# A change to a kernel

A Trainium2 kernel in raw Bass. Each change is traced through the code before it is run; then its result is given, and at the end why.

## The inputs

From the reference program:

~~~python
D_MODEL = 1024
BATCH = 1
SEQ = 512
DEPTH = 2
DEC_BATCH = 8
DEC_SEQ = 4
PAST_LEN = 1024
PAGE_SIZE = 128
N_META = 16
N_MIXERS = 2
N_MLA_LAYERS = (DEPTH + 1) // 2
N_LRU_LAYERS = DEPTH // 2
N_HEADS = 16
Q_LORA = 384
KV_LORA = 256
QK_NOPE = 64
QK_ROPE = 32
V_HEAD = 64
ROPE_THETA = 10000.0
ATTN_SCALE = (QK_NOPE + QK_ROPE) ** -0.5
Q_BLOCK = 128
LRU_WIDTH = D_MODEL
LRU_BLOCKS = 8
LRU_BLOCK = LRU_WIDTH // LRU_BLOCKS
CONV_W = 4
LRU_C = 8.0
D_FF = ((8 * D_MODEL + 3 * 256 - 1) // (3 * 256)) * 256
ALPHA = (2 * DEPTH) ** 0.25
BETA = (8 * DEPTH) ** -0.25
NORM_EPS = 1e-5
kernel_name = 'hybrid_mla_rglru_decoder_step'
~~~

The reference program's inputs, by name, type and shape:

~~~text
x_prompt: float32 [1, 512, 1024]
x_sample: float32 [8, 4, 1024]
cache_latent: float32 [1, 80, 128, 256]
cache_krope: float32 [1, 80, 128, 32]
page_table: int32 [8, 8]
state_lru_h: float32 [1, 8, 1024]
state_conv: float32 [1, 8, 3, 1024]
meta_tokens: float32 [16, 1024]
mla_w_in: float32 [1, 1024, 672]
mla_q_norm: float32 [1, 384]
mla_w_q_up: float32 [1, 384, 1536]
mla_kv_norm: float32 [1, 256]
mla_w_uk: float32 [1, 256, 16, 64]
mla_w_uv: float32 [1, 256, 16, 64]
mla_w_o: float32 [1, 1024, 1024]
lru_w_in: float32 [1, 1024, 2048]
lru_conv_w: float32 [1, 4, 1024]
lru_conv_b: float32 [1, 1024]
lru_w_a: float32 [1, 8, 128, 128]
lru_b_a: float32 [1, 1024]
lru_w_i: float32 [1, 8, 128, 128]
lru_b_i: float32 [1, 1024]
lru_lambda: float32 [1, 1024]
lru_w_o: float32 [1, 1024, 1024]
ffn_w_gu: float32 [2, 1024, 5632]
ffn_w_down: float32 [2, 2816, 1024]
ln_g: float32 [2, 2, 1024]
ln_b: float32 [2, 2, 1024]
~~~

## The kernel

This version passes the check below. Parts that the changes do not touch are left out, as marked.

~~~python
from contextlib import ExitStack
import numpy as np
import concourse.bass as bass
from concourse import mybir
F32 = mybir.dt.float32
F32R = mybir.dt.float32r
BF16 = mybir.dt.bfloat16
I32 = mybir.dt.int32
ALU = mybir.AluOpType
ACT = mybir.ActivationFunctionType
AX = mybir.AxisListType
P = 128
D = 1024
KD = D // P
SEQ, META = 512, 16
NP = SEQ + META
B, TS = 8, 4
NS = B * TS
T = NP + NS
TH = T // 2
HEADS, NOPE, ROPE, VH = 16, 64, 32, 64
QL_R, KV_R = 384, 256
KQ, KC = QL_R // P, KV_R // P
# ... lines 24 to 32 left out
EPS = 1e-5
# ... lines 34 to 36 left out
PR_AT = (0, 128, 384, 768, 1280, 1808)
XR = T // 5
# ... lines 39 to 41 left out
V_CB, V_BA, V_BI, V_LAM, V_QN, V_KN = 96, 104, 112, 120, 128, 131
NV = 133
# ... lines 44 to 51 left out
W_D = KD * 2 * P
# ... lines 53 to 76 left out
def trunk(nc, x_prompt, x_sample, cache_latent, cache_krope, page_table, state_lru_h, state_conv, meta_tokens,
# ... lines 78 to 83 left out
    with ExitStack() as ctx:
# ... lines 85 to 91 left out
        def area(at, end):
            pos = [at]
            def put(name, shape, dt=F32):
                t, pos[0] = place(name, shape, dt, pos[0])
                assert pos[0] <= end, (name, pos[0], end)
                return t
            put.at = lambda: pos[0]
            return put
        xT = sb("xT", [P, KD, T])
        xh = sb("xh", [P, KD, T], F32R)
        xl = sb("xl", [P, KD, T], F32R)
        raw = [sb(f"raw{s}", [P, W_MAX]) for s in range(2)]
        ident = sb("ident", [P, P])
# ... lines 105 to 108 left out
        vec = sb("vec", [P, NV])
# ... lines 110 to 112 left out
        stT = sb("stT", [P, KD, 32])
        stat = sb("stat", [P, 2, T])
        ring_at = top[0]
        wh = [sb(f"wh{s}", [P, W_MAX], F32R) for s in range(2)]
        wl = [sb(f"wl{s}", [P, W_MAX], F32R) for s in range(2)]
        ring_end = top[0]
        reg = top[0]
        LIMIT = nc.sbuf_top
        put = area(reg, LIMIT)
        z = put("z", [P, KQ + KC, T])
        krs = put("krs", [P, T])
        trig = put("trig", [P, T])
        pages = put("pages", [1, B * PAGES], I32)
        wuv = put("wuv", [P, KC, HEADS * VH])
        wq = [put(f"wq{s}", [P, KQ, P]) for s in range(2)]
        wuk = put("wuk", [P, KC, P])
# ... lines 129 to 136 stand in the diff
        late_at = reg + 50000
        qlat = put("qlat", [P, KC, B, HEADS, TS])
        qrot = put("qrot", [P, B, HEADS, TS])
        wukT = [put(f"wukT{s}", [NOPE, KV_R]) for s in range(2)]
        mx = put("mx", [P, 2])
        rsum = put("rsum", [P, 4])
        Ctok = [put(f"Ctok{s}", [P, PAGES, KV_R + 2 * ROPE]) for s in range(2)]
        Ctok.append(area(heads_at, LIMIT)("Ctok2", [P, PAGES, KV_R + 2 * ROPE]))
        OL = put("OL", [P, KC, HEADS, B, TS])
        put = area(LIMIT - 28672, LIMIT)
        xin = put("xin", [XR, 5, D])
        prow = put("prow", [P, 2, P])
# ... lines 149 to 156 stand in the diff
        PT = put("PT", [P, 4, NP])
        PT4 = put("PT4", [META, META])
        put = area(ring_at, ring_at + 4 * W_MAX)
        CT = put("CT", [P, KC, PAST])
        qs = [put(f"qs{s}", [P, KC, ROWS]) for s in range(3)]
        qrs = [put(f"qrs{s}", [P, ROWS]) for s in range(3)]
        PTn = put("PTn", [NS, ROWS])
        put = area(ring_at + 8 * W_MAX, ring_at + 12 * W_MAX)
        CTR = put("CTR", [P, PAST])
        Ps = put("Ps", [P, PAST + NS])
        PTs = put("PTs", [P, PAGES, ROWS])
        put = area(reg, LIMIT)
# ... lines 169 to 175 left out
        put = area(reg, LIMIT)
# ... lines 177 to 192 left out
        put = area(LIMIT - 4160, LIMIT)
        hrow = put("hrow", [36, D])
        put = area(reg, LIMIT)
        yrow = [put(f"yrow{s}", [P, D]) for s in range(2)]
        ps = ctx.enter_context(nc.psum_tensor("ps", [P, 8 * 512], F32))
        def pair(j, lo=0, hi=P):
            return ps[lo:hi, 1024 * j:1024 * j + 1024].rearrange("p (h c) -> p h c", h=2)[:, :, 0:TH]
        def halves(ap):
            return ap.rearrange("p (h c) -> p h c", h=2)
        def samples_of(t):
            return t[:, UP:UL].rearrange("p (b s) -> p b s", b=B)[:, :, 0:TS]
        def sem(name):
            return ctx.enter_context(nc.semaphore(name))
        raw_in = [sem("raw_in0"), sem("raw_in1")]
        hi_ok, lo_ok = sem("hi_ok"), sem("lo_ok")
        t0_ok, t1_ok = sem("t0_ok"), sem("t1_ok")
        f0_ok, f1_ok = sem("f0_ok"), sem("f1_ok")
# ... lines 210 to 216 stand in the diff
            "z_sq", "z_ms", "z_eps", "z_root", "z_inv", "z_ok", "kr_step", "k_rope"))
        s_lt, s_lte, s_lout = sem("lat_turned"), sem("lat_read"), [sem(f"lat_out{s}") for s in range(3)]
        s_v, s_ve, s_vd = sem("v_sum"), sem("v_act"), sem("v_dve")
        wq_in, wuk_in = [sem("wq_in0"), sem("wq_in1")], sem("wuk_in")
        wq_sw, v_cp, q_sum, q_act, q_dve, q_rot = (sem(n) for n in ("wq_sw", "v_cp", "q_sum", "q_act", "q_dve", "q_rot"))
        k_sum, k_act, k_dve = sem("k_sum"), sem("k_act"), sem("k_dve")
        wt_sum, wt_rd, ql_sum, ql_rd = (sem(n) for n in ("wt_sum", "wt_rd", "ql_sum", "ql_rd"))
        sc_sum, sc_max, sc_exp, sc_inv, sc_nrm, pt_sum, pt_rd = (sem(n) for n in (
            "sc_sum", "sc_max", "sc_exp", "sc_inv", "sc_nrm", "pt_sum", "pt_rd"))
        o_sum, o_hi, o_lo = sem("o_sum"), sem("o_hi"), sem("o_lo")
        pg_in = [sem(f"pg_in{s}") for s in range(3)]
        d_q, d_fill, d_fa, d_fd, d_s, d_max, d_exp, d_inv, d_nrm = (sem(n) for n in (
            "d_q", "d_fill", "d_fa", "d_fd", "d_s", "d_max", "d_exp", "d_inv", "d_nrm"))
        d_pt, d_pa, d_pd, d_o, d_oa, d_od, d_v, d_vh, d_vl = (sem(n) for n in (
            "d_pt", "d_pa", "d_pd", "d_o", "d_oa", "d_od", "d_v", "d_vh", "d_vl"))
        n_acc, n_mean, n_dev, n_sq, n_var, n_eps, n_root, n_inv = (sem(n) for n in (
            "n_acc", "n_mean", "n_dev", "n_sq", "n_var", "n_eps", "n_root", "n_inv"))
        n_ssq, n_rest, n_rcp, n_rsq, n_ctr, n_ctrp = (sem(n) for n in ("n_ssq", "n_rest", "n_rcp", "n_rsq", "n_ctr", "n_ctrp"))
        n_t, n_hi, n_lo, n_x = (sem(n) for n in ("n_t", "n_hi", "n_lo", "n_x"))
        m_h, m_l = sem("m_h"), sem("m_l")
        r_pad, r_x0, r_cv, r_xh, r_xl, r_g, r_ge, r_ix, r_a, r_th, r_a2, r_v, r_sq = (
            sem("r_" + n) for n in "pad x0 cv xh xl g ge ix a th a2 v sq".split())
        r_u, r_sm, r_s, r_s2, r_y, r_yh, r_yl, r_hc, r_hh, r_z, r_t, r_te = (
            sem("r_" + n) for n in "u sm s s2 y yh yl hc hh z t te".split())
        r_out = sem("r_out")
        y_t, y_a, y_d, y_out = sem("y_t"), sem("y_a"), sem("y_d"), [sem("y_out0"), sem("y_out1")]
# ... lines 243 to 246 left out
        @block.sync
        def _(sp):
            def slot_free(c):
                if above_zero(c - 1):
                    sp.wait_ge(lo_ok, c - 1)
            def load(w, cols, c, u):
                slot_free(c)
                K_, W_ = w
# ... lines 255 to 270 stand in the diff
                sp.dma_start(prow[r:r + n, 0, :], a).then_inc(in_par, 16)
            for a, r, n in ((lru_conv_b, V_CB, 8), (lru_b_a, V_BA, 8), (lru_b_i, V_BI, 8), (lru_lambda, V_LAM, 8),
                            (mla_q_norm, V_QN, KQ), (mla_kv_norm, V_KN, KC)):
                sp.dma_start(prow[r - 96:r - 96 + n, 1, :],
                             a[0].rearrange("(k p) -> k p", p=P)).then_inc(in_par, 16)
            sp.dma_start(srow[0:24, :], state_conv[0].rearrange("b j d -> (b j) d")).then_inc(in_st, 16)
            sp.dma_start(srow[24:32, :], state_lru_h[0]).then_inc(in_st, 16)
            sp.dma_start(cst[:, 0:P], c_mask).then_inc(in_cst, 16)
            sp.dma_start(cst[:, P:P + B * NS], c_smask).then_inc(in_cst, 16)
            sp.dma_start(trig[:], c_trig).then_inc(in_att, 16)
            sp.dma_start(wuv[:], mla_w_uv[0].rearrange("(k p) h v -> p k (h v)", p=P)).then_inc(in_att, 16)
# ... lines 282 to 284 left out
            for d0, s0, n in ((0, 512, 160), (160, 656, 16), (176, 640, 16), (192, 0, 64)):
                sp.dma_start(last[:, :, d0:d0 + n], win[:, :, s0:s0 + n]).then_inc(raw_in[0], 16)
# ... lines 287 to 295 left out
            def sample_pages(b, u, used=None):
# ... lines 297 to 300 left out
                for n, page in enumerate(numbers):
                    sp.dma_start(Ctok[u][:, n:n + 1, 0:KV_R],
                                 cache_latent[0, bass.ds(page, 1)].rearrange("a p c -> p a c")).then_inc(pg_in[u], 16)
                    sp.dma_start(Ctok[u][:, n, KV_R:KV_R + 2 * ROPE].rearrange("p (a c) -> p a c", a=2),
                                 cache_krope[0, bass.ds(page, 1)].rearrange("a p c -> p a c").broadcast_to(
                                     [P, 2, ROPE])).then_inc(pg_in[u], 16)
            sp.wait_ge(s_xt, KD)
            sp.wait_ge(s_pt_, 2)
            sp.wait_ge(s_stt, 1)
            sp.wait_ge(s_cb, 3)
            sp.wait_ge(s_par, 26)
# ... lines 312 to 332 left out
            def load_gu(layer, half, c, j, q, u):
# ... lines 334 to 337 left out
                for k0, k1 in ((0, 4), (4, 8)):
                    sp.dma_start(view[:, k0:k1, 0:P], gu[:, k0:k1, bass.ds(col, P)]).then_inc(raw_in[u], 16)
                    sp.dma_start(view[:, k0:k1, P:2 * P], gu[:, k0:k1, bass.ds(col + FF, P)]).then_inc(raw_in[u], 16)
            def ffn(base, layer):
                for half in range(2):
                    b0 = base + 15 * half
# ... lines 344 to 362 left out
            for t in range(5):
# ... lines 364 to 367 left out
                else:
                    sp.dma_start(y_sample.rearrange("b t d -> (b t) d"), yrow[0][0:NS, :]).then_inc(y_out[0], 16)
# ... lines 370 to 372 left out
        def _(pe):
            def dense(jp, u, K_, W_, col, rh, rl, done, first=None):
                hi = wh[u][:, 0:K_ * W_].rearrange("p (k n) -> p k n", k=K_)
                lo = wl[u][:, 0:K_ * W_].rearrange("p (k n) -> p k n", k=K_)
                for k in range(K_):
                    if first is not None:
                        first(k)
                    for n, (w, x) in enumerate(((hi, rh), (hi, rl), (lo, rh))):
                        for h in range(2):
                            mm = pe.matmul(ps[:, 1024 * jp + 512 * h:1024 * jp + 512 * h + TH], w[:, k, col:col + P],
# ... lines 383 to 395 stand in the diff
                            for h in range(2):
                                mm = pe.matmul(ps[:, 1024 * jp + 512 * h:1024 * jp + 512 * h + TH],
                                               w[:, k, jp * P:jp * P + P], x[:, k, h * TH:(h + 1) * TH],
                                               start=(k == 0 and i == 0), stop=(k == KD - 1 and i == 2))
                        if k == KD - 1:
                            mm.then_inc((t0_ok, done1)[jp], 1)
            def chunk(c, u, K_, W_, rh, rl, first=None):
                pe.wait_ge(lo_ok, c + 1)
                if above_zero(c):
                    pe.wait_ge(f0_ok, c)
                dense(0, u, K_, W_, 0, rh, rl, t0_ok, first)
                if above_zero(c):
                    pe.wait_ge(f1_ok, c)
                dense(1, u, K_, W_, P, rh, rl, t1_ok)
# ... lines 410 to 414 left out
            def last_chunks(c, us, K_, rh, rl, n):
                pe.wait_ge(lo_ok, c + 1)
                pe.wait_ge(f0_ok, c)
# ... lines 418 to 420 left out
                pe.wait_ge(f1_ok, c)
                dense(1, us[0], K_, 256, P, rh, rl, t1_ok)
                pe.wait_ge(lo_ok, c + 2)
                pe.wait_ge(f0_ok, c + 1)
                dense(0, us[1], K_, 256, 0, rh, rl, t0_ok)
                def beside(k):
                    if k == K_ - 2:
                        pe.wait_ge(n_acc, EARLY * (n + 1))
                        pe.wait_ge(f0_ok, c + 2)
# ... lines 430 to 433 left out
                pe.wait_ge(f1_ok, c + 1)
                dense(1, us[1], K_, 256, P, rh, rl, t1_ok, beside)
                pe.wait_ge(n_ssq, 5 * (n + 1))
                total(3072, 0, ssq, True, False)
                pe.wait_ge(n_sq, KD * n + 7)
                total(3072, 0, sq[0], False, False)
                pe.wait_ge(n_dev, KD * n + 8)
                total(0, 0, xT[:, 7, :], False, True).then_inc(n_rest, 1)
# ... lines 442 to 493 stand in the diff
                for h in range(2):
                    if g >= 6:
                        pe.wait_ge(s_ve if g % 2 == 0 else s_vd, (g - 6) // 2 + 1)
                    bank = 512 * (2 + g % 6)
                    for k in range(KC):
                        mm = pe.matmul(ps[0:n, bank:bank + 512], z[:, KQ + k, kt * P:kt * P + n],
# ... lines 500 to 505 stand in the diff
                    pe.wait_ge(o_lo, (p - 1) * 2)
                for h in range(2):
                    for k in range(KC):
                        mm = pe.matmul(ps[:, 512 * (6 + h):512 * (6 + h) + NP // 2], wuk[:, k, :],
                                       z[:, KQ + k, h * (NP // 2):(h + 1) * (NP // 2)], start=(k == 0), stop=(k == KC - 1))
                mm.then_inc(k_sum, 1)
            def queries(h, u, n):
                if n == 0:
# ... lines 514 to 519 left out
            def scores(h, u, i):
                n = P if i < 4 else META
                bank = 512 * (2 + i % 2)
# ... lines 523 to 534 left out
            def turn(h, u, i):
# ... lines 536 to 539 left out
                bank = 512 * (4 + i % 2)
                for j in range(i + 1):
                    kk = P if j < 4 else META
                    m = P if j == 0 else n
                    at = PR_AT[i] + j * P
# ... lines 545 to 547 left out
            def outputs(h, u):
# ... lines 549 to 553 left out
                for j in range(5):
                    kk = P if j < 4 else META
                    for half in range(2):
# ... lines 557 to 560 left out
                        at = 512 * (6 + half) + q0 - half * hp
# ... lines 562 to 599 left out
            pe.wait_ge(s_lte, 6)
            for n in range(2):
                queries(0, 0, n)
            pe.wait_ge(s_ve, 5)
# ... lines 604 to 615 left out
            def fill(n, u, f):
                at = (0, 2, 4, 1, 3, 5).index(f)
# ... lines 618 to 620 left out
                bank = 512 * (4 + at % 2)
# ... lines 622 to 642 left out
            def sample_turn(b):
# ... lines 644 to 650 left out
                pe.transpose(ps[0:NS, 3584:3584 + ROWS], Ps[0:ROWS, PAST:PAST + NS], ident[0:ROWS, 0:ROWS]).then_inc(d_pt, 1)
            def sample_out(b, u):
# ... lines 653 to 656 left out
                for k in range(KC):
                    at = (1536, 3712)[k]
# ... lines 659 to 695 left out
            for h in range(HEADS):
                for k in range(KC):
                    mm = pe.matmul(ps[64 * (h % 2):64 * (h % 2) + VH, NS * (h // 2):NS * (h // 2 + 1)],
                                   wuv[:, k, VH * h:VH * (h + 1)], OL[:, k, h, :, :].rearrange("p b t -> p (b t)"),
                                   start=(k == 0), stop=(k == KC - 1))
            mm.then_inc(d_v, 1)
            pe.wait_ge(d_vl, 1)
            for c in (C_WO, C_WO + 1):
                chunk(c, c % 2, KD, 256, xh, xl)
            last_chunks(C_WO + 2, (C_WO % 2, 1 - C_WO % 2), KD, xh, xl, 0)
            def ffn(base, layer, n):
# ... lines 707 to 713 stand in the diff
                    body = lambda c, j, q, u: chunk(c, u, FH, 256, hh, hl)
                    if half == 0:
                        chunk_loop(pe, b0 + FH, 4, body, tail=0)
                    else:
                        c = b0 + FH
                        for j in range(2):
                            chunk(c + j, (c + j) % 2, FH, 256, hh, hl)
                        last_chunks(c + 2, (c % 2, 1 - c % 2), FH, hh, hl, n + 1)
# ... lines 722 to 728 stand in the diff
                    dense(0, u, KD, 256, 0, xh, xl, t0_ok)
                    pe.wait_ge(f1_ok, c)
                    dense(1, u, KD, 256, P, xh, xl, r_g)
                pe.wait_ge(r_xl, j + 1)
                pe.wait_ge(r_ge, j * 2)
                for g in range(2):
                    for n, (w, x) in enumerate(((wh[u], xch), (wh[u], xcl), (wl[u], xch))):
                        for h in range(2):
                            at = 1024 * (2 + g) + 512 * h
                            mm = pe.matmul(ps[:, at:at + TH], w[:, W_D + g * P:W_D + (g + 1) * P],
                                           x[:, h * TH:(h + 1) * TH], start=(n == 0), stop=(n == 2))
                mm.then_inc(t1_ok, 1)
# ... lines 741 to 753 left out
            for t in range(5):
                n = P if t < 4 else NS
                t0 = META + P * t
# ... lines 757 to 761 left out
                for k in range(KD):
                    at = 1024 * (t % 2) + k * P
# ... lines 764 to 766 left out
        def _(act):
            def split(c, q, u, w):
                act.wait_ge(raw_in[u], q * 64 + 64)
                if above_zero(c - 1):
                    act.wait_ge(t1_ok, c - 1)
                act.activation(wh[u][:, 0:w], raw[u][:, 0:w], ACT.Copy).then_inc(hi_ok, 1)
            def split_next(c, q, u, w):
                if isinstance(c, int):
# ... lines 775 to 814 stand in the diff
                act.wait_ge(sc_max, h * 5 + (i + 1))
                act.activation(Pr[u][0:n, PR_AT[i]:PR_AT[i] + w], ps[0:n, 512 * (2 + i % 2):512 * (2 + i % 2) + w],
                               ACT.Exp, bias=mx[0:n, i % 2:i % 2 + 1],
                               accum_out=rsum[0:n, i % 2:i % 2 + 1]).then_inc(sc_exp, 1)
            def read_pt(h, i):
                n = P if i < 4 else META
                m = min(i + 1, 4)
                bank = 512 * (4 + i % 2)
                act.wait_ge(pt_sum, h * 5 + (i + 1))
                act.activation(PT[:, 0:m, P * i:P * i + n],
                               ps[:, bank:bank + m * n].rearrange("p (j q) -> p j q", j=m), ACT.Copy).then_inc(pt_rd, 1)
                if i == 4:
                    act.activation(PT4[:], ps[0:META, bank + 4 * n:bank + 5 * n], ACT.Copy).then_inc(pt_rd, 1)
            def read_k(p):
                act.wait_ge(k_sum, p + 1)
                act.activation(K[0][0:NOPE, :].rearrange("p (h c) -> p h c", h=2), pair(3, 0, 64)[:, :, 0:NP // 2],
                               ACT.Copy).then_inc(k_act, 1)
            def read_q(h, u):
# ... lines 833 to 835 left out
                act.activation(halves(Q[u][0:NOPE, :]), pair(0, 0, 64), ACT.Copy, scale=SCALE).then_inc(q_act, 1)
            def outputs_hi(h, p, u):
                act.wait_ge(o_sum, h + 1)
                dst = xh[64 * u:64 * u + 64, bass.ds(p, 1), 0:NP].rearrange("p a (h c) -> p (a h) c", h=2)
                act.activation(dst, pair(3, 64 * u, 64 * u + 64)[:, :, 0:NP // 2], ACT.Copy).then_inc(o_hi, 1)
# ... lines 841 to 869 left out
            def fills(n, parts):
                for at in parts:
                    f = {0: 0, 1: 2, 2: 4}[at]
                    act.wait_ge(d_fill, n * 6 + (at + 1))
                    half = slice(512 * (f % 2), 512 * (f % 2) + 512)
                    dst = CT[:, f // 2, half] if f < 4 else CTR[64:P, half]
                    bank = 512 * (4 + at % 2)
                    act.activation(dst, ps[P - dst.shape[0]:P, bank:bank + 512], ACT.Copy).then_inc(d_fa, 1)
            def turned(b):
                act.wait_ge(d_pt, b + 1)
                act.activation(PTs[:].rearrange("p j r -> p (j r)"), ps[:, 3072:3584], ACT.Copy).then_inc(d_pa, 1)
            def latent_out(b):
                act.wait_ge(d_o, b + 1)
                act.activation(OL[:, 0, :, bass.ds(b, 1), :].rearrange("p h a t -> p h (a t)"),
                               ps[:, 1536:1536 + ROWS].rearrange("p (h t) -> p h t", t=TS), ACT.Copy).then_inc(d_oa, 1)
# ... lines 885 to 904 left out
            act.activation(xh[:, :, NP:T], ps[:, 0:KD * NS].rearrange("p (k t) -> p k t", k=KD), ACT.Copy).then_inc(d_vh, 1)
            def square(n, k):
# ... lines 907 to 909 left out
                act.activation((sq[k % 2] if k else ssq)[:], xT[:, k, :], ACT.Square).then_inc(n_sq, 1)
# ... lines 911 to 922 left out
            def norm(n, final=False):
                act.wait_ge(n_rest, n + 1)
                act.activation(halves(acc[:]), pair(0), ACT.Copy).then_inc(n_rcp, 1)
                act.activation(halves(stat[:, 1, :]), pair(0), ACT.Square).then_inc(n_rsq, 1)
                act.wait_ge(n_eps, n + 1)
                act.activation(stat[:, 1, :], stat[:, 0, :], ACT.Sqrt).then_inc(n_root, 1)
                for k in range(KD):
                    act.wait_ge(n_t, KD * n + k + 1)
                    bias = vec[:, V_B + KD * n + k:V_B + KD * n + k + 1]
                    dst = xT if final else xh
                    act.activation(dst[:, k, :], xT[:, k, :], ACT.Identity, bias=bias).then_inc(n_hi, 1)
            def up(base, layer, half, c, j, q, u):
                split_next(c, q, u, W_D)
                act.wait_ge(t0_ok, c + 1)
                act.activation(halves(sg[u][:]), pair(0), ACT.Silu).then_inc(f0_ok, 1)
                act.wait_ge(f1_ok, c + 1)
                act.activation(hh[:, bass.ds(j, 1), :].rearrange("p a t -> p (a t)"), ht[u][:], ACT.Copy).then_inc(m_h, 1)
            def ffn(base, layer):
                for half in range(2):
                    b0 = base + 15 * half
# ... lines 943 to 952 left out
            def gates(c, j, u):
                act.wait_ge(t1_ok, c + 1)
# ... lines 955 to 962 left out
            def scale_of_input(j, u):
                act.wait_ge(r_v, j + 1)
                act.activation(th[u][:], th[u][:], ACT.Sqrt, scale=0.25).then_inc(r_sq, 1)
            def lru(c, j, q, u):
# ... lines 967 to 969 left out
                act.wait_ge(t0_ok, c + 1)
# ... lines 971 to 975 left out
                act.activation(U[u][:, UP:UL].rearrange("p (b s) -> p b s", b=B)[:, :, 3:7],
                               ps[:, 512 + NP - TH:512 + TH].rearrange("p (b s) -> p b s", b=B),
                               ACT.Copy).then_inc(f0_ok, 1)
                act.wait_ge(f0_ok, c + 1)
# ... lines 980 to 982 left out
                act.activation(xc[:, 0:UL - 3], U[u][:, 0:UL - 3], ACT.Identity, scale=col(vec, V_CW, j),
                               bias=col(vec, V_CB, j)).then_inc(r_x0, 1)
# ... lines 985 to 987 left out
                act.wait_ge(t1_ok, c)
                act.activation(xch[:, 0:NP], xc[:, 0:NP], ACT.Copy)
                act.activation(xch[:, NP:T].rearrange("p (b s) -> p b s", b=B),
                               samples_of(xc), ACT.Copy).then_inc(r_xh, 1)
                act.wait_ge(r_g, j + 1)
                if above_zero(j - 1):
                    act.wait_ge(r_yl, j - 1)
                act.activation(halves(gel[u][:]), pair(1), ACT.Gelu_apprx_tanh).then_inc(f1_ok, 1)
# ... lines 996 to 999 left out
            act.activation(hrow[:, 0:512], ps[0:36, 2048:2560], ACT.Copy).then_inc(r_te, 1)
# ... lines 1001 to 1004 left out
            for t in range(5):
# ... lines 1006 to 1009 left out
                act.activation(yrow[t % 2][0:n, 0:512], ps[0:n, 1024 * (t % 2):1024 * (t % 2) + 512],
                               ACT.Copy).then_inc(y_a, 1)
        @block.vector
        def _(dve):
            def split(c, u, w):
                dve.wait_ge(hi_ok, c + 1)
                dve.tensor_tensor(wl[u][:, 0:w], raw[u][:, 0:w], wh[u][:, 0:w].bitcast(F32),
                                  ALU.subtract).then_inc(lo_ok, 1)
            def split_next(c, u, w):
                if isinstance(c, int):
                    split(c + 1, (c + 1) % 2, chunk_cols(c + 1))
                else:
# ... lines 1022 to 1042 stand in the diff
                ins.then_inc(s_par, 1)
                dve.wait_ge(s_par, steps[0])
            lam = vec[:, V_LAM:V_LAM + KD]
            neg, y, s2, ser, den, sv = (spt[:, n, :] for n in range(6))
# ... lines 1047 to 1053 stand in the diff
            step(dve.tensor_tensor(sv, sv, y, ALU.mult))
            step(dve.tensor_tensor(s2, sv, sv, ALU.mult))
            step(dve.tensor_scalar(ser, s2, 1.0 / 17, 1.0 / 15, ALU.mult, ALU.add))
            for d in (13, 11, 9, 7, 5, 3, 1):
                step(dve.tensor_tensor(ser, ser, s2, ALU.mult))
                step(dve.tensor_scalar(ser, ser, 1.0 / d, None, ALU.add))
            step(dve.tensor_tensor(ser, ser, sv, ALU.mult))
            step(dve.tensor_scalar(s2, lam, -1.0, 0.0, ALU.mult, ALU.max))
            step(dve.scalar_tensor_tensor(s2, ser, 2.0, s2, ALU.mult, ALU.add))
# ... lines 1063 to 1092 stand in the diff
                n = P if kt < 4 else META
                dve.wait_ge(s_v, g + 1)
                bank = 512 * (2 + g % 6)
                dve.tensor_copy(V[0:n, kt, h * 512:(h + 1) * 512], ps[0:n, bank:bank + 512]).then_inc(s_vd, 1)
            def top_score(h, i):
                n = P if i < 4 else META
                w = P * i + n
                dve.wait_ge(sc_sum, h * 5 + (i + 1))
                dve.tensor_reduce(mx[0:n, i % 2:i % 2 + 1], ps[0:n, 512 * (2 + i % 2):512 * (2 + i % 2) + w], AX.X,
                                  ALU.max, negate=True).then_inc(sc_max, 1)
            def normalise(h, u, i):
                n = P if i < 4 else META
                w = P * i + n
                dve.wait_ge(sc_exp, h * 5 + (i + 1))
                dve.reciprocal(rsum[0:n, 2 + i % 2:3 + i % 2], rsum[0:n, i % 2:i % 2 + 1]).then_inc(sc_inv, 1)
                dve.wait_ge(sc_inv, h * 5 + (i + 1))
                p = Pr[u][0:n, PR_AT[i]:PR_AT[i] + w]
                dve.tensor_scalar(p, p, rsum[0:n, 2 + i % 2:3 + i % 2], None, ALU.mult).then_inc(sc_nrm, 1)
            def read_k(p):
                dve.wait_ge(k_sum, p + 1)
                dve.tensor_copy(K[1][0:NOPE, :].rearrange("p (h c) -> p h c", h=2),
                                pair(3, 64, P)[:, :, 0:NP // 2]).then_inc(k_dve, 1)
            def read_q(h, u):
# ... lines 1116 to 1118 left out
                dve.tensor_tensor(halves(Q[u][64:P, :]), pair(0, 64, P), halves(trig[64:P, :]), ALU.mult).then_inc(q_dve, 1)
            def outputs_lo(h, p, u):
                dve.wait_ge(o_hi, h + 1)
                rows = slice(64 * u, 64 * u + 64)
                dst = xl[rows, bass.ds(p, 1), 0:NP].rearrange("p a (h c) -> p (a h) c", h=2)
# ... lines 1124 to 1126 left out
            def head(p, u, first=False):
                h, v = p * 2 + u, 1 - u
                last = isinstance(h, int) and h == HEADS - 1
                for i in range(5):
# ... lines 1131 to 1133 left out
                    if i == 2:
                        dve.wait_ge(ql_sum, h + 1)
                        for k in range(KC):
                            dst = qlat[:, k, :, bass.ds(h, 1), :].rearrange("p b a t -> p b (a t)")
# ... lines 1138 to 1157 left out
            def fills(n, parts):
                for at in parts:
                    f = {3: 1, 4: 3, 5: 5}[at]
                    dve.wait_ge(d_fill, n * 6 + (at + 1))
                    half = slice(512 * (f % 2), 512 * (f % 2) + 512)
                    dst = CT[:, f // 2, half] if f < 4 else CTR[64:P, half]
                    bank = 512 * (4 + at % 2)
                    dve.tensor_copy(dst, ps[P - dst.shape[0]:P, bank:bank + 512]).then_inc(d_fd, 1)
            def turned(b):
                dve.wait_ge(d_pt, b + 1)
                dve.tensor_copy(PTn[:], ps[0:NS, 3584:3584 + ROWS]).then_inc(d_pd, 1)
# ... lines 1169 to 1172 left out
            def sample(b, more=True):
# ... lines 1174 to 1178 left out
                dve.tensor_reduce(mx[0:ROWS, 0:1], ps[0:ROWS, 0:PAST + NS], AX.X, ALU.max, negate=True).then_inc(d_max, 1)
# ... lines 1180 to 1182 left out
                dve.reciprocal(rsum[0:ROWS, 2:3], rsum[0:ROWS, 0:1]).then_inc(d_inv, 1)
                dve.wait_ge(d_inv, b + 1)
                dve.tensor_scalar(Ps[0:ROWS, :], Ps[0:ROWS, :], rsum[0:ROWS, 2:3], None, ALU.mult).then_inc(d_nrm, 1)
# ... lines 1186 to 1196 left out
            dve.tensor_tensor(xl[:, :, NP:T], ps[:, 0:KD * NS].rearrange("p (k t) -> p k t", k=KD),
                              xh[:, :, NP:T].bitcast(F32), ALU.subtract).then_inc(d_vl, 1)
# ... lines 1199 to 1209 left out
            def last_residuals(c, n, scale):
                def shift(k):
                    dve.tensor_tensor(halves(xT[:, k, :]), halves(xT[:, k, :]), pair(2), ALU.subtract).then_inc(n_dev, 1)
# ... lines 1213 to 1270 left out
            def ffn(base, layer):
                for half in range(2):
                    b0 = base + 15 * half
# ... lines 1274 to 1543 left out
~~~

## The check

Each version is built for the chip and then run in the instruction-level simulator with its race detector on. The run must end, and the outputs must be finite and agree with the reference within bounds. A version can fail by a data race, a semaphore race, a deadlock, NaN or inf, wrong values, a read of memory that it has not written, or a refusal by the build. The simulator fills memory that was never written with NaN and refuses most reads of bytes that still belong to an earlier tile.

## Change 1, to the kernel above

~~~diff
--- before.py
+++ after.py
@@ -129,8 +129,9 @@
         heads_at = put.at()
         K = [put(f"K{s}", [P, NP]) for s in range(2)]
         Q = [put(f"Q{s}", [P, T]) for s in range(2)]
+        Vs = [put(f"Vs{s}", [P, 5, VH]) for s in range(2)]
+        zsq = area(heads_at, put.at())("zsq", [P, KQ + KC, T])
         rt = put("rt", [32, 2, T])
-        Vs = [put(f"Vs{s}", [P, 5, VH]) for s in range(2)]
         assert put.at() - heads_at >= 4 * PAGES * (KV_R + 2 * ROPE)
         lat = [put(f"lat{s}", [P, KV_R + ROPE]) for s in range(2)]
         cnew = put("cnew", [NS, KV_R + ROPE])
@@ -149,8 +150,6 @@
         srow = put("srow", [32, D])
         cst = put("cst", [P, P + B * NS])
         spt = put("spt", [P, 6, KD])
-        put = area(ring_at, ring_end)
-        zsq = put("zsq", [P, KQ + KC, T])
         put = area(ring_at, ring_end)
         V = put("V", [P, 5, HEADS * VH])
         Pr = [put(f"Pr{s}", [P, PR_AT[5]]) for s in range(2)]
@@ -210,7 +209,7 @@
         in_x = [sem(f"in_x{t}") for t in range(5)]
         in_id, in_par, in_st, in_cst, in_att = (sem(n) for n in ("in_id", "in_par", "in_st", "in_cst", "in_att"))
         in_pg = sem("in_pg")
-        s_ones, s_xt, s_xe, s_xh0 = (sem(n) for n in ("ones_ok", "x_turned", "x_read", "x_hi"))
+        s_ones, s_xt, s_xe, s_xea, s_xh0 = (sem(n) for n in ("ones_ok", "x_turned", "x_read_dve", "x_read_act", "x_hi"))
         s_pt_, s_pte, s_stt, s_ste = (sem(n) for n in ("par_turned", "par_read", "st_turned", "st_read"))
         s_par, s_parA, s_cb = sem("par_step"), sem("par_act"), sem("masks_ok")
         s_zsq, s_zms, s_zeps, s_zroot, s_zinv, s_z, s_kr, s_kp2 = (sem(n) for n in (
@@ -255,16 +254,16 @@
                 view = raw[u][:, 0:K_ * W_].rearrange("p (k n) -> p k n", k=K_)
                 for k0, k1 in (w4 if K_ == KD else w4d):
                     sp.dma_start(view[:, k0:k1, :], cols(k0, k1)).then_inc(raw_in[u], 16)
+            win = mla_w_in[0].rearrange("(k p) n -> p k n", p=P)
+            load((KD, 256), lambda k0, k1: win[:, k0:k1, 0:256], 0, 0)
+            sp.dma_start(ident[:], c_ident).then_inc(in_id, 16)
             sp.dma_start(xin[0:META, 0, :], meta_tokens).then_inc(in_x[0], 16)
             sp.dma_start(xin[META:XR, 0, :], x_prompt[0, 0:XR - META, :]).then_inc(in_x[0], 16)
             for t in range(1, 4):
                 sp.dma_start(xin[:, t, :], x_prompt[0, XR * t - META:XR * (t + 1) - META, :]).then_inc(in_x[t], 16)
             sp.dma_start(xin[0:NP - 4 * XR, 4, :], x_prompt[0, 4 * XR - META:SEQ, :]).then_inc(in_x[4], 16)
             sp.dma_start(xin[NP - 4 * XR:XR, 4, :], x_sample.rearrange("b t d -> (b t) d")).then_inc(in_x[4], 16)
-            sp.dma_start(ident[:], c_ident).then_inc(in_id, 16)
-            win = mla_w_in[0].rearrange("(k p) n -> p k n", p=P)
-            for c in range(2):
-                load((KD, 256), lambda k0, k1: win[:, k0:k1, 256 * c:256 * c + 256], c, c)
+            load((KD, 256), lambda k0, k1: win[:, k0:k1, 256:512], 1, 1)
             for a, r, n in ((ln_g.rearrange("l s (k p) -> (l s k) p", p=P), V_G, 32),
                             (ln_b.rearrange("l s (k p) -> (l s k) p", p=P), V_B, 32),
                             (lru_conv_w[0].rearrange("j (k p) -> (j k) p", p=P), V_CW, 32)):
@@ -383,13 +382,16 @@
                                            x[:, k, h * TH:(h + 1) * TH], start=(k == 0 and n == 0),
                                            stop=(k == K_ - 1 and n == 2))
                 mm.then_inc(done, 1)
-            def behind_norm(c, u, n, done1):
+            def side_by_side(c, u, n, done1, before=None):
                 pe.wait_ge(lo_ok, c + 1)
-                pe.wait_ge(f0_ok, c)
-                pe.wait_ge(f1_ok, c)
+                if c:
+                    pe.wait_ge(f0_ok, c)
+                    pe.wait_ge(f1_ok, c)
                 hi = wh[u][:, 0:W_D].rearrange("p (k n) -> p k n", k=KD)
                 lo = wl[u][:, 0:W_D].rearrange("p (k n) -> p k n", k=KD)
                 for k in range(KD):
+                    if before is not None:
+                        before(k)
                     pe.wait_ge(n_lo, KD * n + k + 1)
                     for jp in range(2):
                         for i, (w, x) in enumerate(((hi, xh), (hi, xl), (lo, xh))):
@@ -442,52 +444,53 @@
                 pe.wait_ge(n_sq, KD * n + 8)
                 total(3072, 0, sq[1], False, True).then_inc(n_var, 1)
                 pe.wait_ge(n_rsq, n + 1)
-            pe.wait_ge(in_id, 16)
-            for k in range(KD):
-                if k >= 4:
-                    pe.wait_ge(s_xe, k - 3)
-                for t in range(5):
+            def turn_x(k):
+                if 2 <= k < KD:
+                    pe.wait_ge(s_xe, k - 1)
+                    pe.wait_ge(s_xea, k - 1)
+                for t in range(5 if k < KD else 0):
                     if k == 0:
                         pe.wait_ge(in_x[t], 16 if t in (1, 2, 3) else 32)
-                    at = 1024 * (k % 4) + (XR * t if t < 3 else 512 + XR * (t - 3))
+                    at = 1024 * (2 + k % 2) + (XR * t if t < 3 else 512 + XR * (t - 3))
                     mm = pe.transpose(ps[:, at:at + XR], xin[:, t, k * P:(k + 1) * P], ident[0:XR, 0:XR])
-                mm.then_inc(s_xt, 1)
-            pe.wait_ge(s_xe, 5)
+                    if t == 4:
+                        mm.then_inc(s_xt, 1)
+            pe.wait_ge(in_id, 16)
+            turn_x(0)
+            turn_x(1)
+            side_by_side(0, 0, 0, t1_ok, lambda k: turn_x(k + 2))
+            pe.wait_ge(s_xe, KD)
+            pe.wait_ge(s_xea, KD)
             pe.wait_ge(in_par, 144)
-            pe.transpose(ps[:, 0:96], prow[0:96, 0, :], ident[0:96, 0:96]).then_inc(s_pt_, 1)
-            pe.transpose(ps[:, 96:NV], prow[0:NV - 96, 1, :], ident[0:NV - 96, 0:NV - 96]).then_inc(s_pt_, 1)
-            pe.wait_ge(s_xe, 6)
+            pe.transpose(ps[:, 2048:2048 + 96], prow[0:96, 0, :], ident[0:96, 0:96]).then_inc(s_pt_, 1)
+            pe.transpose(ps[:, 2048 + 96:2048 + NV], prow[0:NV - 96, 1, :],
+                         ident[0:NV - 96, 0:NV - 96]).then_inc(s_pt_, 1)
             pe.wait_ge(in_st, 32)
             for k in range(KD):
-                mm = pe.transpose(ps[:, 1024 + 32 * k:1024 + 32 * k + 32], srow[:, k * P:(k + 1) * P],
+                mm = pe.transpose(ps[:, 3072 + 32 * k:3072 + 32 * k + 32], srow[:, k * P:(k + 1) * P],
                                   ident[0:32, 0:32])
             mm.then_inc(s_stt, 1)
-            pe.wait_ge(s_xh0, KD)
-            pe.wait_ge(n_lo, KD)
-            pe.wait_ge(s_pte, 1)
-            pe.wait_ge(s_ste, 1)
-            for c in range(3):
-                chunk(c, c % 2, KD, 256, xh, xl)
-            pe.wait_ge(s_ones, 4)
-            for jp, tiles, o in ((2, range(KQ), 1), (3, range(KQ, KQ + KC), 2)):
+            chunk(1, 1, KD, 256, xh, xl)
+            def mean_squares(jp, tiles, o):
                 for n in tiles:
                     pe.wait_ge(s_zsq, n + 1)
                     for h in range(2):
                         mm = pe.matmul(ps[:, 1024 * jp + 512 * h:1024 * jp + 512 * h + TH], ones[:, o, :],
                                        zsq[:, n, h * TH:(h + 1) * TH], start=(n == tiles[0]), stop=(n == tiles[-1]))
                 mm.then_inc(s_zms, 1)
+            pe.wait_ge(s_ones, 4)
+            pe.wait_ge(s_pte, 1)
+            pe.wait_ge(s_ste, 1)
+            mean_squares(2, range(KQ), 1)
+            pe.wait_ge(lo_ok, 3)
+            pe.wait_ge(f0_ok, 2)
+            dense(0, 0, KD, 256, 0, xh, xl, t0_ok)
+            pe.wait_ge(f1_ok, 2)
+            dense(1, 0, KD, 256, P, xh, xl, t1_ok,
+                  lambda k: mean_squares(3, range(KQ, KQ + KC), 2) if k == 3 else None)
+            pe.wait_ge(in_att, 32)
             pe.wait_ge(s_z, KQ + KC)
-            pe.wait_ge(s_kr, 4)
-            for t in range(6):
-                t0, n = (P * t, P) if t < 4 else ((SEQ, META) if t == 4 else (NP, NS))
-                if t >= 2:
-                    pe.wait_ge(s_lte, t - 1)
-                bank = 512 * (t % 2)
-                for k in range(KC):
-                    pe.transpose(ps[0:n, bank + k * P:bank + (k + 1) * P], z[:, KQ + k, t0:t0 + n], ident[:])
-                pe.transpose(ps[0:n, bank + KV_R:bank + KV_R + ROPE], krs[64:96, t0:t0 + n],
-                             ident[64:96, 64:96]).then_inc(s_lt, 1)
-            pe.wait_ge(in_att, 32)
+            pe.wait_ge(s_zeps, 2)
             g = 0
             for kt in range(5):
                 n = P if kt < 4 else META
@@ -500,6 +503,17 @@
                                        wuv[:, k, h * 512:(h + 1) * 512], start=(k == 0), stop=(k == KC - 1))
                     mm.then_inc(s_v, 1)
                     g += 1
+                for t in ((kt,) if kt < 4 else (4, 5)):
+                    t0, n = (P * t, P) if t < 4 else ((SEQ, META) if t == 4 else (NP, NS))
+                    if t == 0:
+                        pe.wait_ge(s_kr, 4)
+                    if t >= 2:
+                        pe.wait_ge(s_lte, t - 1)
+                    bank = 512 * (t % 2)
+                    for k in range(KC):
+                        pe.transpose(ps[0:n, bank + k * P:bank + (k + 1) * P], z[:, KQ + k, t0:t0 + n], ident[:])
+                    pe.transpose(ps[0:n, bank + KV_R:bank + KV_R + ROPE], krs[64:96, t0:t0 + n],
+                                 ident[64:96, 64:96]).then_inc(s_lt, 1)
             def keys(p):
                 pe.wait_ge(wuk_in, (p + 1) * 16)
                 if above_zero(p):
@@ -707,7 +721,7 @@
                 for half in range(2):
                     b0 = base + 15 * half
                     if half == 0:
-                        behind_norm(b0, b0 % 2, n + 1, t1_ok)
+                        side_by_side(b0, b0 % 2, n + 1, t1_ok)
                     chunk_loop(pe, b0 + (half == 0), FH - (half == 0),
                                lambda c, j, q, u: chunk(c, u, KD, 256, xh, xl), tail=0)
                     pe.wait_ge(m_l, (layer * 2 + half + 1) * FH)
@@ -722,7 +736,7 @@
             ffn(C_FF0, 0, 0)
             def lru(c, j, q, u):
                 if isinstance(c, int) and c == C_LRU:
-                    behind_norm(c, u, 2, r_g)
+                    side_by_side(c, u, 2, r_g)
                 else:
                     pe.wait_ge(lo_ok, c + 1)
                     pe.wait_ge(f0_ok, c)
@@ -775,40 +789,44 @@
                     split(c + 1, (c + 1) // 2, (c + 1) % 2, chunk_cols(c + 1))
                 else:
                     split(c + 1, q + u, 1 - u, w)
+            split(0, 0, 0, W_D)
             for k in range(KD):
+                act.wait_ge(s_xt, k + 1)
+                act.activation(xT[:, k, 0:3 * XR], ps[:, 1024 * (2 + k % 2):1024 * (2 + k % 2) + 3 * XR],
+                               ACT.Copy).then_inc(s_xea, 1)
                 act.wait_ge(s_xe, k + 1)
+                act.wait_ge(s_xea, k + 1)
                 act.activation(xh[:, k, :], xT[:, k, :], ACT.Copy).then_inc(s_xh0, 1)
-            split(0, 0, 0, W_D)
-            act.wait_ge(s_par, 2)
-            act.activation(spt[:, 1, :], spt[:, 0, :], ACT.Exp).then_inc(s_parA, 1)
+            split(1, 0, 1, W_D)
             for c in range(3):
-                if c < 2:
-                    split_next(c, 0, 0, 0)
                 act.wait_ge(t0_ok, c + 1)
                 act.activation(halves(z[:, 2 * c, :]), pair(0), ACT.Copy).then_inc(f0_ok, 1)
-            act.wait_ge(t1_ok, 3)
-            for n in range(KQ + KC):
-                act.wait_ge(f0_ok, n // 2 + 1)
-                if n % 2:
-                    act.wait_ge(f1_ok, n // 2 + 1)
-                act.activation(zsq[:, n, :], z[:, n, :], ACT.Square).then_inc(s_zsq, 1)
-            for n in range(2):
-                act.wait_ge(s_zeps, n + 1)
-                act.activation(stat[:, n, :], stat[:, n, :], ACT.Sqrt).then_inc(s_zroot, 1)
-            for t in range(6):
-                n = P if t < 4 else (META if t == 4 else NS)
-                act.wait_ge(s_lt, t + 1)
-                if t in (2, 3, 4):
-                    act.wait_ge(s_lout[t % 2], 32 * (t // 2))
-                dst = lat[t % 2] if t < 5 else cnew
-                act.activation(dst[0:n, :], ps[0:n, 512 * (t % 2):512 * (t % 2) + KV_R + ROPE],
-                               ACT.Copy).then_inc(s_lte, 1)
-            for g in range(0, 10, 2):
-                kt, h = g // 2, g % 2
+                act.wait_ge(f0_ok, c + 1)
+                act.activation(zsq[:, 2 * c, :], z[:, 2 * c, :], ACT.Square).then_inc(s_zsq, 1)
+                if c < 2:
+                    act.wait_ge(f1_ok, c + 1)
+                    act.activation(zsq[:, 2 * c + 1, :], z[:, 2 * c + 1, :], ACT.Square).then_inc(s_zsq, 1)
+                if c == 0:
+                    split(2, 1, 0, W_D)
+                    act.wait_ge(s_par, 2)
+                    act.activation(spt[:, 1, :], spt[:, 0, :], ACT.Exp).then_inc(s_parA, 1)
+                else:
+                    act.wait_ge(s_zeps, c)
+                    act.activation(stat[:, c - 1, :], stat[:, c - 1, :], ACT.Sqrt).then_inc(s_zroot, 1)
+            for kt in range(5):
                 n = P if kt < 4 else META
+                g = 2 * kt
                 act.wait_ge(s_v, g + 1)
                 bank = 512 * (2 + g % 6)
-                act.activation(V[0:n, kt, h * 512:(h + 1) * 512], ps[0:n, bank:bank + 512], ACT.Copy).then_inc(s_ve, 1)
+                act.activation(V[0:n, kt, 0:512], ps[0:n, bank:bank + 512], ACT.Copy).then_inc(s_ve, 1)
+                for t in ((kt,) if kt < 4 else (4, 5)):
+                    n = P if t < 4 else (META if t == 4 else NS)
+                    act.wait_ge(s_lt, t + 1)
+                    if t in (2, 3, 4):
+                        act.wait_ge(s_lout[t % 2], 32 * (t // 2))
+                    dst = lat[t % 2] if t < 5 else cnew
+                    act.activation(dst[0:n, :], ps[0:n, 512 * (t % 2):512 * (t % 2) + KV_R + ROPE],
+                                   ACT.Copy).then_inc(s_lte, 1)
             def exp(h, u, i):
                 n = P if i < 4 else META
                 w = P * i + n
@@ -1022,21 +1040,25 @@
                     split(c + 1, 1 - u, w)
             for n, v in enumerate((1.0 / D, 1.0 / QL_R, 1.0 / KV_R, 1.0 / (EARLY * P))):
                 dve.memset(ones[:, n, :], v).then_inc(s_ones, 1)
+            split(0, 0, W_D)
             for k in range(KD + 1):
                 if k < KD:
                     dve.wait_ge(s_xt, k + 1)
-                    at = 1024 * (k % 4)
-                    dve.tensor_copy(xT[:, k, 0:3 * XR], ps[:, at:at + 3 * XR])
-                    dve.tensor_copy(xT[:, k, 3 * XR:T], ps[:, at + 512:at + 512 + 2 * XR]).then_inc(s_xe, 1)
+                    at = 1024 * (2 + k % 2) + 512
+                    dve.tensor_copy(xT[:, k, 3 * XR:T], ps[:, at:at + 2 * XR]).then_inc(s_xe, 1)
                 if k >= 1:
                     dve.wait_ge(s_xh0, k)
                     dve.tensor_tensor(xl[:, k - 1, :], xT[:, k - 1, :], xh[:, k - 1, :].bitcast(F32),
                                       ALU.subtract).then_inc(n_lo, 1)
-            split(0, 0, W_D)
+            split(1, 1, W_D)
+            def latents(c):
+                dve.wait_ge(t1_ok, c + 1)
+                dve.tensor_copy(halves(z[:, 2 * c + 1, :]), pair(1)).then_inc(f1_ok, 1)
+            latents(0)
             dve.wait_ge(s_pt_, 2)
-            dve.tensor_copy(vec[:], ps[:, 0:NV]).then_inc(s_pte, 1)
+            dve.tensor_copy(vec[:], ps[:, 2048:2048 + NV]).then_inc(s_pte, 1)
             dve.wait_ge(s_stt, 1)
-            dve.tensor_copy(stT[:].rearrange("p k r -> p (k r)"), ps[:, 1024:1024 + 32 * KD]).then_inc(s_ste, 1)
+            dve.tensor_copy(stT[:].rearrange("p k r -> p (k r)"), ps[:, 3072:3072 + 32 * KD]).then_inc(s_ste, 1)
             steps = [0]
             def step(ins):
                 steps[0] += 1
@@ -1047,7 +1069,7 @@
             dve.wait_ge(s_pte, 1)
             step(dve.tensor_scalar(s2, lam, -1.0, None, ALU.mult))
             step(dve.tensor_tensor(neg, lam, s2, ALU.min))
-            split_next(0, 0, 0)
+            split(2, 0, W_D)
             dve.wait_ge(s_parA, 1)
             step(dve.tensor_scalar(den, y, 2.0, None, ALU.add))
             step(dve.reciprocal(sv, den))
@@ -1063,30 +1085,25 @@
             step(dve.tensor_scalar(cdec[:, 0, :], s2, -LRU_C / 2, None, ALU.mult))
             step(dve.tensor_scalar(cdec[:, 1, :], s2, LRU_C / 2, None, ALU.mult))
             dve.tensor_scalar(hvec[:], vec[:, V_BA:V_BA + 16], 0.5, None, ALU.mult).then_inc(s_par, 1)
-            for c in range(3):
-                if c == 1:
-                    split_next(1, 0, 0)
-                dve.wait_ge(t1_ok, c + 1)
-                if c < 2:
-                    dve.tensor_copy(halves(z[:, 2 * c + 1, :]), pair(1)).then_inc(f1_ok, 1)
+            latents(1)
+            for n, tiles in enumerate((range(KQ), range(KQ, KQ + KC))):
+                dve.wait_ge(s_zms, n + 1)
+                dve.tensor_scalar(halves(stat[:, n, :]), pair(2 + n), EPS, None, ALU.add).then_inc(s_zeps, 1)
+                dve.wait_ge(s_zroot, n + 1)
+                dve.reciprocal(stat[:, n, :], stat[:, n, :]).then_inc(s_zinv, 1)
+                dve.wait_ge(s_zinv, n + 1)
+                for k in tiles:
+                    g = V_QN + k
+                    dve.scalar_tensor_tensor(z[:, k, :], z[:, k, :], vec[:, g:g + 1], stat[:, n, :],
+                                             ALU.mult, ALU.mult).then_inc(s_z, 1)
             dve.wait_ge(in_att, 32)
+            dve.wait_ge(t1_ok, 3)
             dve.tensor_tensor(halves(rt[:, 0, :]), pair(1, 0, 32), halves(trig[0:32, :]), ALU.mult).then_inc(s_kr, 1)
             dve.tensor_tensor(halves(rt[:, 1, :]), pair(1, 32, 64), halves(trig[32:64, :]), ALU.mult).then_inc(f1_ok, 1)
             dve.wait_ge(f1_ok, 3)
             dve.wait_ge(s_kr, 1)
             for r in (64, 96):
                 dve.tensor_tensor(krs[r:r + 32, :], rt[:, 0, :], rt[:, 1, :], ALU.add).then_inc(s_kr, 1)
-            for n in range(2):
-                dve.wait_ge(s_zms, n + 1)
-                dve.tensor_scalar(halves(stat[:, n, :]), pair(2 + n), EPS, None, ALU.add).then_inc(s_zeps, 1)
-            for n in range(2):
-                dve.wait_ge(s_zroot, n + 1)
-                dve.reciprocal(stat[:, n, :], stat[:, n, :]).then_inc(s_zinv, 1)
-            for n in range(KQ + KC):
-                dve.wait_ge(s_zinv, 1 if n < KQ else 2)
-                g = V_QN + n
-                dve.scalar_tensor_tensor(z[:, n, :], z[:, n, :], vec[:, g:g + 1], stat[:, 0 if n < KQ else 1, :],
-                                         ALU.mult, ALU.mult).then_inc(s_z, 1)
             dve.nop().then_inc(s_kr, 1)
             for g in range(1, 10, 2):
                 kt, h = g // 2, g % 2
~~~

### Trace

1. The diff, hunk by hunk.
   - Memory: `zsq` leaves the ring for the bytes of `K`, `Q`, `Vs`. `rt` and `Vs` swap places.
   - Semaphores: `s_xea` is new; `s_xe` now counts DVE reads only.
   - SP: chunk 0's weights load first and chunk 1's after the inputs.
   - PE helper: `side_by_side` gains `before` and skips the f waits at c = 0.
   - PE start: `turn_x` uses pairs 2 and 3 and interleaves with chunk 0. Parameter and state transposes go to 2048 and 3072. `mean_squares` is split around and inside chunk 2.
   - PE, V phase: the latent transposes move into the `kt` loop, and their `s_kr` wait goes with them.
   - ACT: splits, half of the x copies, squares, roots, and V and latent reads are interleaved.
   - DVE: second half of the x copies, `latents(c)`, normalisation before the `rt` products.

2. Does `zsq` fit? K is 2·528·4 = 4224 bytes, Q is 2·560·4 = 4480 and Vs is 2·5·64·4 = 2560, in all 11264. `zsq` needs 5·560·4 = 11200, so it does. The assert compares 11264 + 4480 = 15744 with 4·8·320 = 10240, as the code writes it; it holds. The sum of `put` is unchanged.

3. Does `zsq` overlap `xin`? `heads_at` is reg + 28224, and `cnew` ends near reg + 47400. After that `put` still places about 32800 bytes below LIMIT, so `xin` at LIMIT − 28672 starts above reg + 51000. The two are disjoint. Rows 0:64 of K are written after `k_sum`, and the matmul behind that increment follows the PE reads of `zsq`; the Trainium skill's TensorE page says matmuls complete in program order. This closes.

4. x turning. `turn_x(0)` writes banks 4 and 5, `turn_x(1)` writes 6 and 7. `turn_x(2)` waits `s_xe` 1 and `s_xea` 1, which are DVE's read of bank 5 and ACT's of bank 4. `turn_x(7)` waits for 6 on both, which covers k = 5. `turn_x(8)` and `turn_x(9)` do nothing. ACT takes columns 0:336 and DVE 336:560, in different banks. The `xh` copy waits on both counts, and DVE's `xl` waits `s_xh0`.

5. Can that loop deadlock? PE at k waits `n_lo` k + 1. DVE gives it in iteration k + 1 after `s_xt` k + 2, and `turn_x(k + 1)` was issued at step k − 1 (or before the loop for k = 0). ACT and DVE split chunk 0 first, so `lo_ok` 1 arrives. It does not deadlock.

6. Parameters. PE waits `s_xe` and `s_xea` 8, then writes 2048:2181 and 3072:3328, and DVE reads exactly those. `mean_squares(2, ...)` overwrites bank 4 only after `s_pte`, and pair 3 is used after `s_ste`. These are ordered.

7. Chunk 2's split: `split(2, 1, 0, W_D)` waits `raw_in[0]` 128 and `t1_ok` 1, so wh[0] is free. DVE waits `hi_ok` 3. `s_par` 2 is reached by DVE before its own `split(2, ...)`, and ACT's split needs nothing from DVE beyond `f1_ok` 1. No cycle.

8. Squares. ACT's `s_zsq` runs 2, 4, 5 in the order of tiles 0 to 4. `mean_squares(2)` needs 3, from chunk 1's `t0_ok` 2. DVE's `latents(1)` gives `f1_ok` 2, then `s_zeps` 1 lets ACT past its first root. The inner `mean_squares(3)` at k = 3 of the second dense needs `s_zsq` 5, which follows `t0_ok` 3, already given by the first dense. Its banks 6 and 7 are apart from the open groups in 2 and 3. DVE's in-place scaling of z follows `s_zms`, hence ACT's reads. All closed.

9. V phase. Who still reads the PSUM banks when PE starts V? The PE waits are now `pe.wait_ge(in_att, 32)`, `pe.wait_ge(s_z, KQ + KC)`, `pe.wait_ge(s_zeps, 2)`. The V bank is `bank = 512 * (2 + g % 6)`: g = 0 is bank 2, g = 1 bank 3, g = 4 and 5 are banks 6 and 7. `s_zeps` 2 covers pairs 2 and 3. Banks 0 and 1 are free through z[4]. Banks 2 and 3 are `pair(1)`, where chunk 2's second dense left the rotary rows.

10. Who reads those rows? DVE: `dve.wait_ge(t1_ok, 3)`, then `rt[:, 0, :]` from `pair(1, 0, 32)` and `rt[:, 1, :]` from `pair(1, 32, 64)`, the latter incrementing `f1_ok` to 3. In the new DVE order both stand after the loop that raises `s_z` to 5. So `s_z` 5 says nothing about them.

11. Does another wait cover this? `s_kr` 4 would, but it now stands under `if t == 0`, after the `h` loop of kt = 0, so both g = 0 and g = 1 have been issued. The `g >= 6` waits do not apply. `t1_ok` 3 orders only PE's chunk 2 before DVE. `f1_ok` 3 is not waited by PE here. The old code had `pe.wait_ge(s_kr, 4)` ahead of all V matmuls; that cover is gone.

12. Overlap: g = 0 writes partitions 0:128 and columns 1024:1536, and DVE reads partitions 0:64 of 1024:1304. g = 1 writes bank 3, where DVE reads 1536:1816. On release of `s_z` 5, PE's matmul and DVE's multiply meet in the same bank and quadrants. The Trainium skill's PSUM page makes this a collision as well as a lost value.

13. Remaining places. V in the ring overlays wh[0], wh[1] and part of wl[0]; its writes follow `s_v`, hence PE's chunk 2. Latent banks 0 and 1 keep the `s_lte` waits. No new operand is illegal for its engine.

14. Forecast: the unordered pair is present on every schedule, ahead of any wrong value in the key rotation. A race report on PSUM banks 2 and 3, between the first V matmuls and DVE's `rt` products, should come first.

Verdict before the run: it fails with a data race (chance of passing: 4 in 100).

### Result

The version failed with a data race.

~~~text
PsumBankConflict: PSUM bank conflict (core 0): PE WRITE(ps) and the earlier DVE READ(ps) both use PSUM bank 2, partitions 0-31, and nothing orders them: the earlier instruction is DVE instruction #64 and engine PE is only synchronized with DVE instructions through #63.
Prior Instruction I-8791 : DVE TensorTensor wait:S[t1_ok]>=3 out=[dt.float32@rt_84_set:[[1120, 32], [1, 560]]] in=[dt.float32@ps_set+1024:[[4096, 32], [512, 2], [1, 280]], dt.float32@trig_71_set:[[560, 32], [1, 560]]] op=AluOpType.mult  update:S[kr_step]++1
Current Instruction I-2210 :  PE Matmult wait:S[z_eps]>=2 out=[dt.float32@ps_set+1024:[[4096, 128], [1, 512]]] in=[dt.float32@wuv_73_set:[[2048, 128], [1, 512]], dt.float32@z_69_set+1680:[[2800, 128], [1, 128]]] start_tensor_calc=True stop_tensor_calc=False tile_size=(128, 128) tile_position=(0, 0) 
~~~

## Trying a fix

Steps 9 to 12 found this. The message's earlier DVE instruction #64 is the `rt[:, 0, :]` product, and PE's write at 1024 is V group g = 0. `s_z` 5 covers DVE only through #63. The repair must order both `pair(1)` reads before g = 0; `f1_ok` 3 follows them.

~~~diff
--- before.py
+++ after.py
@@ -492,4 +492,5 @@
             pe.wait_ge(s_z, KQ + KC)
             pe.wait_ge(s_zeps, 2)
+            pe.wait_ge(f1_ok, 3)
             g = 0
             for kt in range(5):
~~~

`f1_ok` reaches 3 only at the second `rt` product, which follows #64 in DVE's queue, so banks 2 and 3 are free before g = 0 and g = 1. DVE needs only chunk 2's `t1_ok` 3 and `in_att` for it, so no cycle arises. `s_kr` 4 still guards the `krs` transposes. The main risk is a hidden fault in unprinted lines, such as the writers of `Vs`, which now shares bytes with `zsq`. Chance of passing: 82 in 100.

The patched version failed with a semaphore race.

~~~text
SemaphoreRace: Pool (I-10121) waits for semaphore $137 kr_step >= 3, which can be met by DVE (I-8792) (incremented it to 1), DVE (I-8796) (incremented it to 2), DVE (I-8797) (incremented it to 3) and also by DVE (I-8792) (incremented it to 1), DVE (I-8796) (incremented it to 2), DVE (I-8798) (incremented it to 4): on hardware the wait may pass after either.
~~~

### A second try, on top of the first

The first cause held: the bank conflict is gone, and a second fault that it hid now shows. A Pool instruction in left-out code waits for `kr_step` 3. DVE's I-8792, I-8796, I-8797 and I-8798 match the `rt[:, 0, :]` product, the two `krs` adds and `dve.nop().then_inc(s_kr, 1)`. The nop may count before the second add completes, so 3 need not mean that both `krs` rows are written. Before the change the zms, zroot and zinv waits stood between the adds and the nop; the `s_zinv` wait needed a DVE reciprocal queued behind the adds. The change moved the normalisation ahead of the adds, so the nop follows them with no wait. The nop must be ordered after count 3. A wait on DVE supplies this for Pool's wait and for PE's `s_kr` 4 alike.

~~~diff
--- before.py
+++ after.py
@@ -1106,4 +1106,5 @@
             for r in (64, 96):
                 dve.tensor_tensor(krs[r:r + 32, :], rt[:, 0, :], rt[:, 1, :], ALU.add).then_inc(s_kr, 1)
+            dve.wait_ge(s_kr, 3)
             dve.nop().then_inc(s_kr, 1)
             for g in range(1, 10, 2):
~~~

Only the product and the two adds can now supply the first three counts, and the nop's increment follows the increments that Pool's wait counts. DVE waits only for its own issued instructions, so no cycle arises and the final count stays 4. PE's `s_kr` 4 then covers both `krs` rows. The remaining risk is a further fault in left-out lines, for instance the writers of `Vs`. Chance of passing: 80 in 100.

The patched version passed the check.

The passing run confirms that both waits together satisfy the check; the patched version was not run on a chip. The patch cures both faults. It gives up overlap of V groups 0 and 1 with the `rt` products, and DVE's first V copy, which already stood behind the `krs` adds in its queue, now waits until both have completed. "DVE needs only chunk 2's `t1_ok` 3 and `in_att`" is false: the `s_zms`, `s_zroot` and `s_zinv` waits precede that product in DVE's order. Pool's code and the writers of `Vs` are left out, as the tries say.

## Why change 1 failed

In the passing kernel `pe.wait_ge(s_kr, 4)` stood ahead of every V matmul and guarded the reuse of banks 2 and 3 as well as `krs`.

The deciding rule is the Trainium skill's PSUM page: TensorE writing and VectorE reading one bank × quadrant together raises an error and spoils reads. A chip is exposed too; not run.

The second fault has its own rule. Where every increment adds one, as here, an increment that a wait for at least a count did not count is safe only when it is ordered after the wait or after the increments that the wait counted. The bare `nop` was ordered after neither.

The trace in hindsight. Steps 9 to 12 decided the first fault, and the first run confirms bank 2; the same exposure in bank 3 for g = 1 was not reported separately. The trace never weighed what the reordering did to the `nop`: step 1 lists normalisation before the `rt` products, and step 11 treats `s_kr` 4 only as a wait of PE.

Step 13 is false where it says V overlays "part of wl[0]". V takes 5·1024·4 = 20480 bytes. `dense` with `FH` = 11 and 256 columns needs slots of at least 2816 floats, 11264 bytes, so `wh[0]` and `wh[1]` cover at least 22528 and V ends inside them. Step 3 closes the reuse of `zsq` by naming only K; the writers of `Q` and `Vs` stand partly in left-out lines, and the pass of the patched version reports no race there.

To carry over. When a wait moves down together with the block it seemed to serve, list every PSUM bank whose reuse it also guarded, and check that the first write to each still follows the last read on the other engine. When work moves away from in front of a bare increment, check that the increment is still ordered either after the counts that another engine waits for or after that wait itself.
